# A change to a kernel

A Trainium2 kernel in raw Bass. Each change is traced through the code before it is run; then its result is given, and at the end why.

## The inputs

From the reference program:

~~~python
D_MODEL = 1024
BATCH = 1
SEQ = 256
DEPTH = 2
DEC_BATCH = 8
DEC_SEQ = 4
PAST_LEN = 256
PAGE_SIZE = 128
HEAD_DIM = 64
BLK = 128
ROPE_THETA = 10000.0
LN_EPS = 1e-5
RMS_EPS = 1e-6
TINY = 1e-30
ALPHA = (2 * DEPTH) ** 0.25
BETA = (8 * DEPTH) ** -0.25
N_EVEN = (DEPTH + 1) // 2
N_ODD = DEPTH // 2
HG_HEADS = 8
HG_DK = 64
HG_DV = 64
HG_CHUNK = 64
NSA_HEADS = 8
NSA_KV_HEADS = 2
NSA_GROUP = NSA_HEADS // NSA_KV_HEADS
CMP_BLOCK = 32
SEL_BLOCK = 64
SEL_RATIO = SEL_BLOCK // CMP_BLOCK
SEL_TOPN = 8
SEL_FORCE = 1e4
NSA_WINDOW = 512
EVEN_SPLITS = (HG_HEADS * HG_DK, HG_HEADS * HG_DK, HG_HEADS * HG_DV, HG_HEADS * HG_DV,
               NSA_HEADS * HEAD_DIM, 2 * NSA_KV_HEADS * HEAD_DIM, 2 * NSA_KV_HEADS * HEAD_DIM,
               2 * NSA_KV_HEADS * HEAD_DIM, 3 * NSA_HEADS)
EVEN_IN = sum(EVEN_SPLITS)
EVEN_MIX = HG_HEADS * HG_DV + NSA_HEADS * HEAD_DIM
DIL_HEADS = 16
DIL_CONFIGS = ((128, 1), (512, 4), (2048, 16))
DIL_MAX_WINDOW = 2048
PEER_HEADS = 8
~~~

The reference program's inputs, by name, type and shape:

~~~text
x_prompt: float32 [1, 256, 1024]
x_sample: float32 [8, 4, 1024]
state_hgrn: float32 [1, 8, 8, 64, 64]
cache_cmp_kv: float32 [1, 20, 128, 2, 2, 64]
cache_slc_kv: float32 [1, 20, 128, 2, 2, 64]
cache_win_kv: float32 [1, 8, 256, 2, 2, 64]
cache_dil_kv: float32 [1, 8, 256, 2, 16, 64]
page_table: int32 [8, 2]
hg_gamma: float32 [3, 512]
even_w_in: float32 [1, 1024, 3352]
even_w_out: float32 [1, 1024, 1024]
hg_norm_g: float32 [1, 512]
nsa_cmp_pe: float32 [1, 32, 2, 64]
odd_w_in: float32 [1, 1024, 3072]
odd_w_out: float32 [1, 1024, 1024]
ln_mix_g: float32 [2, 1024]
ln_mix_b: float32 [2, 1024]
peer_w_q: float32 [2, 1024, 2048]
peer_sub_keys: float32 [2, 8, 2, 128, 128]
peer_u: float32 [2, 16384, 1024]
peer_v: float32 [2, 16384, 1024]
ln_ffn_g: float32 [2, 1024]
ln_ffn_b: float32 [2, 1024]
~~~

## The kernel

This version passes the check below. Parts that the changes do not touch are left out, as marked.

~~~python
from contextlib import ExitStack
import numpy as np
import concourse.bass as bass
from concourse import mybir
F32 = mybir.dt.float32
U32 = mybir.dt.uint32
I32 = mybir.dt.int32
ALU = mybir.AluOpType
ACT = mybir.ActivationFunctionType
AX = mybir.AxisListType.X
D = 1024
KC = D // 128
SEQ = 256
DEC_B, DEC_T = 8, 4
NS = DEC_B * DEC_T
PAST = 256
PAGE = 128
NPG = PAST // PAGE
NTOK = SEQ + NS
ROWS = (128, 128, NS)
TILES = len(ROWS)
DEPTH = 2
ALPHA = float((2 * DEPTH) ** 0.25)
LN_EPS, RMS_EPS, TINY = 1e-5, 1e-6, 1e-30
HD = 64
SCALE = HD ** -0.5
HG = 8
KV, GR = 2, 4
NBLK = PAST // 32
MASKED = -1e30
LEAST = -1e28
HEADS = 16
HP = HEADS // 2
DIL = ((128, 1), (512, 4), (2048, 16))
PH, PK, NK = 8, 16, 128
EXPERTS = NK * NK
SLOTS = PH * PK
# ... lines 38 to 43 left out
V0, G0, Q0, CMP0, SLC0, WIN0, GATE0, EVEN_ROWS = 0, 512, 1024, 1536, 1792, 2048, 2304, 2328
def shape_constants():
    half = HD // 2
    inv = np.float32(10000.0) ** (-np.arange(half, dtype=np.float32) / np.float32(half))
# ... lines 48 to 55 left out
        count = np.zeros(dist.shape, np.float32)
# ... lines 57 to 60 left out
    causal = np.zeros((128, 2, SEQ), np.float32)
    dil_mask = np.zeros((128, 2, SEQ), np.float32)
    dil_count = np.zeros((128, 2, SEQ), np.float32)
    cmp_mask = np.zeros((128, 2, NBLK), np.float32)
    for t in range(2):
        seen, count = reach(p + 128 * t, np.arange(SEQ))
# ... lines 67 to 71 left out
    seen, count = reach(PAST + tok % DEC_T, np.concatenate([np.arange(PAST), PAST + np.arange(NS) % DEC_T]))
    own = np.concatenate([np.ones((128, PAST), bool), tok[:, None] // DEC_T == np.arange(NS)[None] // DEC_T], 1)
    new_causal = np.where(seen & own, 0, MASKED).astype(np.float32)
# ... lines 75 to 82 left out
    parts = dict(
        ident=np.eye(128), cos=cos, sin=sin, causal=causal, dil_mask=dil_mask, dil_count=dil_count,
        cmp_mask=cmp_mask, new_causal=new_causal, new_mask=new_mask, new_count=new_count,
        batch_cols=batch_cols, batch_rows=batch_rows, pool=pool, mean32=np.full((128, NBLK), 1 / 32), fold=fold,
        iota16=np.broadcast_to(np.arange(PK), (128, PK)), row=p[:, None],
    )
    at, cols = {}, []
# ... lines 90 to 92 left out
        at[name] = (n, a.shape[1:])
# ... lines 94 to 97 left out
CONST, CONST_AT, LEVEL_MASKS = shape_constants()
class Steps:
    def __init__(self, k, eng, name):
        self.sem, self.eng, self.n = k.sem(name), eng, 0
# ... lines 102 to 107 left out
        self.nc, self.ctx, self.serial, self.stage_sems = nc, ctx, 0, []
        self.stored, self.n_stored = nc.alloc_semaphore("stored"), 0
        self.side, self.side_set, self.side_sems, self.side_taken, self.hold_side_set = False, 0, {}, [], False
        self.dve_steps = Steps(self, nc.vector, "dve_steps")
# ... lines 112 to 114 left out
        self.ps = ctx.enter_context(nc.psum_tensor("ps", [128, 8, 512], F32))
    def sem(self, name, role=None):
# ... lines 117 to 141 left out
        self.dve_steps.n = 0
        self.dve_steps.sem = self.sem("dve_steps")
    def sbuf(self, name, shape, dt=F32, ctx=None):
        self.serial += 1
        return (ctx or self.ctx).enter_context(self.nc.sbuf_tensor(f"{name}_{self.serial}", shape, dt))
    def c(self, name):
        n, shape = CONST_AT[name]
        size = int(np.prod(shape))
        flat = self.const[:, n:n + size]
        if len(shape) == 2:
            return flat.rearrange("p (a b) -> p a b", b=shape[1])
        return flat
    def bank(self, b):
        return self.ps[:, b, :]
def bc(ap, axis, n):
    ap = ap.unsqueeze(axis)
    shape = list(ap.shape)
    shape[axis] = n
    return ap.broadcast_to(shape)
COL0 = (NS, NS + 128, 0)
SMP = slice(0, NS)
def cols(t):
    return slice(COL0[t], COL0[t] + ROWS[t])
# ... lines 165 to 169 left out
        def _(sp):
            sp.dma_start(k.const[:, :], const).then_inc(loaded, 16)
            sp.dma_start(k.x[:, 0:2, :], x_prompt.rearrange("o (t p) d -> p (o t) d", p=128)).then_inc(loaded, 16)
            sp.dma_start(k.x[0:NS, 2, :], x_sample.rearrange("b t d -> (b t) d")).then_inc(loaded, 16)
            sp.wait_ge(loaded, 48)
class Stage:
    def __init__(self, k, ticks, weight=1.0):
        self.ticks, self.parts, self.sems, self.done = ticks, {}, k.take_side_sems(), []
        self.weights = [weight] * ticks
    def on(self, engine):
        def keep(part):
            self.parts[engine] = part
        return keep
    def run(self, name, eng):
        count = 0
# ... lines 185 to 195 left out
        def _(pe):
            for stage in stages:
                for _ in stage.run("tensor", pe):
                    pass
        @block.vector
        def _(dve):
            for stage in stages:
                for _ in stage.run("vector", dve):
                    pass
        @block.scalar
        def _(act):
            for stage in scalar or stages:
                for _ in stage.run("scalar", act):
                    pass
        @block.gpsimd
        def _(pool):
            for stage in stages:
                if "gpsimd" in stage.parts:
                    stage.parts["gpsimd"](pool)
        @block.sync
        def _(sp):
            for part in ("early loads", "sync"):
                for stage in stages:
                    if part in stage.parts:
                        stage.parts[part](sp)
            for stage in following:
                stage.parts.pop("early loads")(sp)
def chain_ticks(stages, name, eng, ended):
    for n, stage in enumerate(stages):
# ... lines 225 to 233 left out
        at = 0.0
        for stage in stages:
# ... lines 236 to 240 left out
        parts = [chain_ticks(stages, engine, eng, ended[i]) for i, stages in enumerate(chains)]
# ... lines 242 to 248 left out
        def _(pe):
            both("tensor", pe)
        @block.vector
        def _(dve):
            both("vector", dve)
        @block.scalar
        def _(act):
            both("scalar", act)
        @block.gpsimd
        def _(pool):
            for stages in chains:
                for stage in stages:
                    if "gpsimd" in stage.parts:
                        stage.parts["gpsimd"](pool)
        @block.sync
        def _(sp):
            for what, part in loads:
                if isinstance(what, int):
                    sp.wait_ge(ended[what], 3 * part)
                else:
                    what.parts[part](sp)
            if await_stores:
                k.wait_for_stores(sp)
def lasting(stage, us):
    total = sum(stage.weights)
    stage.weights = [w * us / total for w in stage.weights]
    return stage
ALL_BANKS = tuple(range(8))
SIDE_BANKS = tuple(range(2, 8))
def transposes(k, name, groups, banks=ALL_BANKS, loads=(), early=False, waits=()):
    nc, nb = k.nc, len(banks)
    turned, v_out, s_out, loaded = [k.sem(name, n) for n in ("turned", "v_out", "s_out", "loaded")]
    ident = k.c("ident")
    stage = Stage(k, len(groups) + 1, 1.5)
    stage.read = [(turned, len(groups))]
    sizes = [(srcs[0].shape[0], int(np.prod(srcs[0].shape[1:]))) for srcs, _ in groups]
    outs = ((v_out, nc.vector.tensor_copy), (s_out, nc.scalar.copy))
    stage.done = [(outs[side][0], len(range(side, len(groups), 2))) for side in range(2)]
    def out_view(i):
        (rows, width), (srcs, dst) = sizes[i], groups[i]
# ... lines 289 to 293 left out
    def _(sp):
        for dst, src in loads:
            sp.dma_start(dst, src).then_inc(loaded, 16)
# ... lines 297 to 300 left out
        for sem, n in waits:
            pe.wait_ge(sem, n)
        for i, (srcs, dst) in enumerate(groups):
# ... lines 304 to 313 left out
        done, copy = outs[side]
# ... lines 315 to 324 left out
    groups = []
# ... lines 326 to 331 left out
    nc, nb, slots = k.nc, len(banks), wbuf.shape[1]
# ... lines 333 to 339 left out
    ticks = []
# ... lines 341 to 344 left out
    stage = Stage(k, len(ticks), 1.0)
    stage.weights = [0.4 if tick[0][3] == 2 else 1.0 for tick in ticks]
    def load(sp, i):
        j, half = loads[i]
# ... lines 349 to 351 left out
    def _(sp):
        for i in range(slots):
            load(sp, i)
    @stage.on("sync")
    def _(sp):
        for i in range(slots, len(loads)):
            sp.wait_ge(half_done, 2 * n_t * loads[i - slots][0] + 2 * n_t - 1 + loads[i - slots][1])
            load(sp, i)
    @stage.on("tensor")
    def _(pe):
        for tick in ticks:
# ... lines 363 to 383 left out
        for tick in ticks:
# ... lines 385 to 400 left out
    nc, slots, r = k.nc, wbuf.shape[1], ROWS[t]
# ... lines 402 to 404 left out
    pieces, ticks, jobs, after = [], [], [], []
    for at, width in groups:
        n_j, n_c = width // 512, 2048 // width
        base = len(jobs)
        jobs += [(base + j, at // 512 + j) for j in range(n_j)]
        for c0 in range(0, KC, n_c):
# ... lines 411 to 416 left out
    for at, base, n_j, done in after:
# ... lines 418 to 420 left out
    stage = Stage(k, len(ticks), 1.0)
    def load(sp, i):
        c0, n_c, at, width = pieces[i]
# ... lines 424 to 426 left out
    def _(sp):
        for i in range(slots):
            load(sp, i)
    @stage.on("sync")
    def _(sp):
        for i in range(slots, len(pieces)):
            sp.wait_ge(piece_done, i - slots + 1)
            load(sp, i)
# ... lines 435 to 437 left out
        for tick in ticks:
# ... lines 439 to 453 left out
        for tick in ticks:
# ... lines 455 to 464 left out
    nc, slots = k.nc, wbuf.shape[1]
# ... lines 466 to 468 left out
    pieces, ticks, after = [], [], []
    for g, (at, width) in enumerate(groups):
        n_c = 2048 // width
        for c0 in range(0, KC, n_c):
# ... lines 473 to 478 left out
    stage = Stage(k, len(ticks), 1.4)
    def load(sp, i):
        c0, n_c, at, width = pieces[i]
# ... lines 482 to 484 left out
    def _(sp):
        for i in range(slots):
            load(sp, i)
    @stage.on("sync")
    def _(sp):
        for i in range(slots, len(pieces)):
            sp.wait_ge(piece_done, i - slots + 1)
            load(sp, i)
# ... lines 493 to 495 left out
        for tick in ticks:
# ... lines 497 to 513 left out
        for tick in ticks:
# ... lines 515 to 527 left out
    turned, v_out, s_out = [k.sem(name, n) for n in ("turned", "v_out", "s_out")]
    stage = Stage(k, 2, 1.5)
    sides = ((v_out, nc.vector.tensor_copy), (s_out, nc.scalar.copy))
    @stage.on("tensor")
    def _(pe):
        for m in range(4):
            last = nc.tensor.transpose(k.bank(banks[m // 2])[:, 128 * (m % 2):128 * (m % 2 + 1)], rows[:, 128 * m:128 * (m + 1)],
                                       k.c("ident"))
            if m % 2:
                last.then_inc(turned, 1)
        yield
        yield
    def take_out(eng, side):
        done, copy = sides[side]
        yield
        eng.wait_ge(turned, side + 1)
        for first, n, dst in outs:
# ... lines 545 to 555 left out
    stage = Stage(k, 1, 2.5)
    @stage.on("vector")
    def _(dve):
        rotate(k, qk[:, :], qk[:, :], (2, 128), HEADS // 2, tmp)
        nc.vector.memset(k.pad[:, :], 0.0).then_inc(rotated, 1)
        yield
    @stage.on("sync")
    def _(sp):
        sp.wait_ge(rotated, 1)
        dst = out_s[0].rearrange("b t x h d -> (b t) x (h d)")
        for j in range(2):
            k.store(sp, dst[:, 0, 512 * j:512 * (j + 1)], qk[NS * (2 + j):NS * (3 + j), :])
        k.store(sp, dst[:, 1, :], val[0:NS, 2, :])
        k.wait_for_stores(sp)
    return stage
def project_cols(k, name, w, n, outT, wbuf, toks=(slice(0, NTOK),), banks=ALL_BANKS, by=("vector", "scalar")):
    nc, nb, slots = k.nc, len(banks), wbuf.shape[1]
# ... lines 573 to 580 left out
    stage = Stage(k, 2 * n_cols + 1, 0.7 + n_tok / 256)
# ... lines 582 to 584 left out
    def _(sp):
        for j in range(slots):
            load(sp, j)
    @stage.on("sync")
    def _(sp):
        for j in range(slots, n // 256):
            sp.wait_ge(product, 2 * (j - slots + 1))
            load(sp, j)
# ... lines 593 to 612 left out
        for _ in range(2):
# ... lines 614 to 625 left out
        stage.on(engine)(lambda eng, side=side, engine=engine: take_out(eng, side, outs[side], copies[engine]))
# ... lines 627 to 630 left out
    stage = Stage(k, 1)
    ident = k.c("ident")
# ... lines 633 to 658 left out
        copy = nc.scalar.copy
# ... lines 660 to 674 left out
    nc, step = k.nc, k.dve_steps
# ... lines 676 to 680 left out
    nc, step = k.nc, k.dve_steps
# ... lines 682 to 684 left out
    nc, step = k.nc, k.dve_steps
    step(nc.vector.tensor_tensor(z, z, gain, ALU.mult))
    step(nc.vector.tensor_tensor(out, z, bias, ALU.add))
def project_out_and_norm(k, name, catT, w_piece, gain, bias, w, gb, z, stats, tiles=(0, 1, 2), banks=ALL_BANKS, before_loads=()):
    nc, slots = k.nc, w.shape[1]
# ... lines 690 to 693 left out
    per = [len(w_piece(i, w[:, 0])) for i in range(pieces)]
    stage = Stage(k, pieces * n_t * 2 + 3 * n_t, 1.2)
# ... lines 696 to 698 left out
    def bank(n, h):
        return k.bank(banks[2 * n + h])
    def load(sp, i):
        for dst, src in w_piece(i, w[:, i % slots]):
            sp.dma_start(dst, src).then_inc(landed[i % slots], 16)
    @stage.on("early loads")
    def _(sp):
        for sem, n in before_loads:
            sp.wait_ge(sem, n)
        for i in range(slots):
            load(sp, i)
    @stage.on("sync")
    def _(sp):
        sp.dma_start(gb[:, 0, :], gain.partition_broadcast(128)).then_inc(row_landed, 16)
        sp.dma_start(gb[:, 1, :], bias.partition_broadcast(128)).then_inc(row_landed, 16)
        for i in range(slots, pieces):
            sp.wait_ge(used, i - slots + 1)
            load(sp, i)
# ... lines 717 to 734 left out
        for _ in range(3 * n_t):
# ... lines 736 to 738 left out
        for _ in range(pieces * n_t * 2):
# ... lines 740 to 761 left out
        for _ in range(pieces * n_t * 2):
# ... lines 763 to 777 left out
    nc, step = k.nc, k.dve_steps
    t, r = tile_rows
    half = HD // 2
# ... lines 781 to 783 left out
    parts = tmp if isinstance(tmp, list) else [tmp[:, i] for i in range(4)]
# ... lines 785 to 791 left out
def attention(k, name, items, bufs, pairs=(0, 2), turn_banks=(4, 5), before_scores=(), before_values=()):
    nc, step = k.nc, k.dve_steps
    n_items = len(items)
    prob, probT, small = bufs
    scored, masked, expd, ready, turned, copied, summed, left = [
        k.sem(name, s) for s in ("scored", "masked", "expd", "ready", "prob_turned", "copied", "summed", "left")]
# ... lines 798 to 802 left out
    def scores(i):
        if i < n_items:
            count = len(items[i]["scores"])
            for at in range(0, count, 3):
                ticks.append([("scores", i, at, min(at + 3, count))])
    def mask_and_exp(i):
        if i < n_items:
            ticks.append([("mask", i), ("exp", i)])
# ... lines 811 to 827 left out
    def view(i):
        it = items[i]
        return prob[0:it["rows"], i % 3, 0:it["groups"] * it["n"]].rearrange("p (g n) -> p g n", n=it["n"])
# ... lines 831 to 842 left out
    def _(pe):
        def scores(i, a, b):
            if a == 0 and i == 0:
                for sem, n in before_scores:
                    pe.wait_ge(sem, n)
            if a == 0 and i >= 2:
                pe.wait_ge(masked, i - 1)
            for p0, pn, c0, cn, lhsT, rhs, start, stop in items[i]["scores"][a:b]:
                last = nc.tensor.matmul(score_bank(i)[p0:p0 + pn, c0:c0 + cn], lhsT, rhs, start=start, stop=stop)
            if b == len(items[i]["scores"]):
                last.then_inc(scored, 1)
        def turn(r):
            i, j = rounds[r]
            it = items[i]
            pe.wait_ge(ready, i + 1)
            if r >= n_tb:
                pe.wait_ge(copied, r - n_tb + 1)
            k0, kn, _ = it["parts"][j]
# ... lines 861 to 863 left out
            last.then_inc(turned, 1)
        def values(r, a, b):
            i, j = rounds[r]
            k0, kn, mms = items[i]["parts"][j]
            if a == 0:
# ... lines 869 to 871 left out
                pe.wait_ge(copied, r + 1)
                before = sum(1 for n in leaving if n < i)
                if j == 0 and before:
                    pe.wait_ge(left, before)
            for out, lhsT, pick, start, stop in mms[a:b]:
                last = nc.tensor.matmul(out, lhsT, pick(probT[0:kn, r % 2, :]), start=start, stop=stop, skip_group_check=True)
            if b == len(mms):
                last.then_inc(summed, 1)
# ... lines 880 to 889 left out
    def _(dve):
        def mask_and_top(i):
            it = items[i]
            g, n, r = it["groups"], it["n"], it["rows"]
            dve.wait_ge(scored, i + 1)
            if i >= 3:
                dve.wait_ge(turned, rounds_of[i - 3][-1] + 1)
            apart = it.get("apart", n)
            sc = score_bank(i)[0:r, 0:g * apart].rearrange("p (g n) -> p g n", n=apart)[:, :, 0:n]
# ... lines 899 to 903 left out
            nc.vector.tensor_scalar(low(i), top(i), LEAST, -SCALE, ALU.max, ALU.mult).then_inc(masked, 1)
        def normalise(i):
            it = items[i]
            g, n = it["groups"], it["n"]
            dve.wait_ge(expd, i + 1)
# ... lines 909 to 915 left out
            nc.vector.tensor_tensor(view(i), view(i), bc(inv(i), 2, n), ALU.mult).then_inc(ready, 1)
        for tick in ticks:
            for what, *rest in tick:
                if what == "mask":
                    mask_and_top(*rest)
                elif what == "normalise":
                    normalise(*rest)
                elif what == "leave" and rest[0] in leaving:
                    i = rest[0]
                    dve.wait_ge(summed, rounds_of[i][-1] + 1)
                    for dst, src in items[i]["leave"]:
                        last = nc.vector.tensor_copy(dst, src)
                    last.then_inc(left, 1)
            yield
    @stage.on("scalar")
    def _(act):
        def exps(i):
            act.wait_ge(masked, i + 1)
            for g in range(items[i]["groups"]):
                one = view(i)[:, g, :]
                total = {} if items[i]["count"] is not None else dict(accum_out=den(i)[:, g:g + 1])
                last = nc.scalar.activation(one, one, ACT.Exp, bias=low(i)[:, g:g + 1], scale=SCALE, **total)
            last.then_inc(expd, 1)
        def copy(r):
            i, j = rounds[r]
            it = items[i]
            kn, w = it["parts"][j][1], (it["groups"] - 1) * 128 + it["rows"]
            act.wait_ge(turned, r + 1)
            if r >= 2:
                act.wait_ge(summed, r - 1)
            nc.scalar.copy(probT[0:kn, r % 2, 0:w], k.bank(turn_banks[r % n_tb])[0:kn, 0:w]).then_inc(copied, 1)
        for tick in ticks:
            for what, *rest in tick:
                if what == "exp":
                    exps(*rest)
                elif what == "copy":
# ... lines 952 to 957 stand in the diff
        self.ticks = sum(stage.ticks for stage in stages)
        self.weights = [w for stage in stages for w in stage.weights]
        self.sems = [sem for stage in stages for sem in stage.sems]
        self.parts = {}
        for part in ("early loads", "sync"):
            having = [stage.parts[part] for stage in stages if part in stage.parts]
            if having:
                self.parts[part] = lambda sp, having=having: [load(sp) for load in having]
    def run(self, name, eng):
        for stage in self.stages:
            yield from stage.run(name, eng)
def attention_buffers(k, name, width, turned, ctx, items=3):
    return (k.sbuf(name + "_prob", [128, items, width], ctx=ctx), k.sbuf(name + "_probT", [128, 2, turned], ctx=ctx),
            k.sbuf(name + "_small", [128, 4, 3, 4], ctx=ctx))
class StateInputs:
# ... lines 973 to 982 left out
def recurrence(k, h, hT, inputs, fin, norm_g, state_prompt, state_sample, rows, beside, cache_loads):
    nc, step = k.nc, k.dve_steps
    C4 = 4
    pT = hT[:, 0:C4, :]
# ... lines 987 to 991 left out
    with ExitStack() as ctx:
# ... lines 993 to 1000 left out
        small = k.sbuf("hg_small", [128, 48], ctx=ctx)
        q_b = k.sbuf("hg_q_b", [128, C4, DEC_B, NS], ctx=ctx)
# ... lines 1003 to 1005 left out
        def _(pe):
            pe.wait_ge(inputs.landed, 16 * inputs.loads)
            nc.tensor.transpose(k.bank(0)[:, 0:12], inputs.gamma[:, :], k.c("ident")[0:12, 0:12]).then_inc(s["gamma_turned"], 1)
            for _ in range(gate_stage.ticks):
                yield
        @gate_stage.on("scalar")
        def _(act):
            nc.scalar.activation(sg[:, :, :], hT[:, :, :], ACT.Sigmoid).then_inc(s["sigmoid"], 1)
            yield
            act.wait_ge(s["bounds_diff"], 1)
            nc.scalar.activation(small[:, 16:28], small[:, 16:28], ACT.Exp).then_inc(s["bounds_exp"], 1)
            for _ in range(gate_stage.ticks - 1):
                yield
        @gate_stage.on("vector")
        def _(dve):
# ... lines 1021 to 1024 left out
            nc.vector.tensor_tensor(small[:, 16:28].rearrange("p (r c) -> p r c", c=4),
                                    small[:, 0:12].rearrange("p (r c) -> p r c", c=4),
                                    bc(small[:, 12:16], 1, 3), ALU.subtract).then_inc(s["bounds_diff"], 1)
# ... lines 1028 to 1052 left out
        def _(pe):
            for n, t in places:
                if n:
                    pe.wait_ge(factors[t], n)
                for hd in range(HG):
                    p = slice(64 * (hd % 2), 64 * (hd % 2) + 64)
                    dst = k.bank(2 * t + hd % 2)[0:ROWS[t], (hd // 2) * ROWS[t]:(hd // 2 + 1) * ROWS[t]]
                    last = nc.tensor.matmul(dst, key[p, hd // 2, cols(t)], pT[p, hd // 2, cols(t)], start=True, stop=True,
                                            skip_group_check=True)
# ... lines 1062 to 1074 left out
        def _(dve):
# ... lines 1076 to 1078 left out
            for n, t in places:
# ... lines 1080 to 1088 left out
                if n == 0:
                    nc.vector.tensor_tensor(pT[:, :, a:b], pT[:, :, a:b], fT[:, :, a:b], ALU.mult).then_inc(factors[t], 1)
# ... lines 1091 to 1178 left out
        def _(sp):
            sp.wait_ge(s["state_ready"], C4)
            k.store(sp, state_prompt[0, 0].rearrange("(c e) k v -> (e k) c v", e=2), fin[:, :, :])
            for c in range(C4):
                dst = state_sample[0, :, 2 * c:2 * c + 2].rearrange("b h k v -> (h k) b v")
                k.store(sp, dst, s0[:, c])
# ... lines 1185 to 1192 left out
        def _(sp):
            sp.dma_start(g[:, :], norm_g.partition_broadcast(128)).then_inc(row, 16)
# ... lines 1195 to 1263 left out
        def _(sp):
            sp.dma_start(self.pages[:, :], a["page_table"].rearrange("b n -> (b n)").partition_broadcast(128)).then_inc(self.pages_in, 16)
            sp.dma_start(self.pe[:, :], a["nsa_cmp_pe"][0].rearrange("r h d -> r (h d)")).then_inc(self.pe_in, 16)
            state_inputs.load(k, sp, a["hg_gamma"], a["state_hgrn"])
        @stage.on("vector")
        def _(dve):
            dve.wait_ge(self.pages_in, 16)
            step(nc.vector.tensor_copy(self.pages_f[:, :], self.pages[:, :]))
            step(nc.vector.tensor_scalar(self.pages_f[:, :], self.pages_f[:, :], float(PAGE), k.c("row"), ALU.mult, ALU.add))
            nc.vector.tensor_copy(self.index[:, :], self.pages_f[:, :]).then_inc(self.index_ready, 1)
            yield
# ... lines 1275 to 1279 left out
        def _(sp):
            for b in range(DEC_B):
                sp.dma_start(self.rows["win"][:, b], a["cache_win_kv"][0, b].rearrange("(n p) x h d -> p n (x h d)", p=128))\
                  .then_inc(self.window_in, 16)
# ... lines 1284 to 1293 left out
class SparseAttention:
# ... lines 1295 to 1306 left out
    def prepare(self, k, outs, ctx):
        nc, step = k.nc, k.dve_steps
        (cmp_p, cmp_s, slc_p, slc_s, win_p, win_s) = outs
        h, qn, gates, gates_s, qT, kT, kc, vc, kTs = (self.h, self.qn, self.gates, self.gates_s, self.qT, self.kT, self.kc, self.vc,
                                                      self.kTs)
        cache, pe_sb = self.caches.rows, self.caches.pe
# ... lines 1313 to 1318 left out
        def _(sp):
            sp.wait_ge(rotated, 1)
            for at, prompt, sample in ((CMP0, cmp_p, cmp_s), (SLC0, slc_p, slc_s), (WIN0, win_p, win_s)):
                k.store(sp, prompt[0, 0].rearrange("(t p) x h d -> p t (x h d)", p=128), h[:, 0:2, at:at + 256])
                k.store(sp, sample[0].rearrange("b t x h d -> (b t) (x h d)"), h[0:NS, 2, at:at + 256])
        @turned_round.on("scalar")
        def _(act):
            for t, r in enumerate(ROWS):
                src = h[0:r, t, Q0:Q0 + 512].rearrange("p (kv g d) -> p g kv d", kv=KV, g=GR)
                dst = qn[0:r, t, :].rearrange("p (g kv d) -> p g kv d", kv=KV, g=GR)
                nc.scalar.copy(dst, src).then_inc(regrouped, 1)
            for t, r in enumerate(ROWS):
                nc.scalar.activation(gates[0:r, t, :], h[0:r, t, GATE0:GATE0 + 24], ACT.Sigmoid).then_inc(gate_done, 1)
# ... lines 1332 to 1334 left out
        def _(dve):
# ... lines 1336 to 1345 left out
            for g in range(GR):
                src = gates[0:NS, 2, :].rearrange("p (a g) -> p a g", g=GR)[:, :, g]
# ... lines 1348 to 1350 left out
        groups = []
# ... lines 1352 to 1360 left out
        turn = transposes(k, "nsa", groups, (6, 7), waits=((self.caches.gathered["slc"], 16 * DEC_B * NPG),
# ... lines 1362 to 1365 left out
        rounds = ((0, 4), (4, 7), (7, 9))
        @pool_stage.on("tensor")
        def _(pe):
# ... lines 1369 to 1371 left out
            pe.wait_ge(self.caches.gathered["cmp"], 16 * DEC_B * NPG)
            for n, (first, end) in enumerate(rounds):
                if n == 2:
                    pe.wait_ge(pooled_out, 1)
                for i in range(first, end):
# ... lines 1377 to 1382 left out
                    for t in range(NPG):
                        last = mm(vv, pool[:, t, :], raw(t)[:, 128:256], start=(t == 0), stop=(t == NPG - 1))
# ... lines 1385 to 1388 left out
        def _(dve):
            dve.wait_ge(pooled, 1)
            nc.vector.tensor_copy(vc[:, 0:4, :].rearrange("p i d -> p (i d)"), k.bank(7)[0:NBLK, :]).then_inc(pooled_out, 1)
# ... lines 1392 to 1395 left out
            nc.vector.tensor_copy(vc[:, 4:7, :].rearrange("p i d -> p (i d)"), k.bank(6)[0:NBLK, 128:512])
            nc.vector.tensor_copy(vc[:, 7:9, :].rearrange("p i d -> p (i d)"), k.bank(7)[0:NBLK, 0:256])
            step(nc.vector.tensor_copy(kc[:, :, :], k.bank(6)[:, 0:NBLK * (1 + DEC_B)].rearrange("p (i c) -> p i c", c=NBLK)))
            yield
        return [lasting(turned_round, 16), lasting(pool_stage, 20), lasting(turn, 16)]
    def attend(self, k, catT, outer):
        nc = k.nc
        h, gates, gates_s, qT, kT, kc, vc, kTs = self.h, self.gates, self.gates_s, self.qT, self.kT, self.kc, self.vc, self.kTs
        cache = self.caches.rows
        q_b = {n: k.sbuf("q_b" + n, [128, DEC_B, GR, NS], ctx=outer) for n in ("nope", "rope")}
        q_new = k.sbuf("q_new", [128, GR, NS], ctx=outer)
        spread, queries_spread = Stage(k, 1), k.sem("queries_spread")
        @spread.on("vector")
        def _(dve):
            nc.vector.tensor_copy(q_new[:, :, :], qT["rope"][:, :, SMP])
            for n in ("nope", "rope"):
                for g in range(GR):
                    last = nc.vector.tensor_tensor(q_b[n][:, :, g, :], bc(qT[n][:, g, SMP], 1, DEC_B), k.c("batch_cols"), ALU.mult)
# ... lines 1414 to 1464 stand in the diff
    stage = Stage(k, 4 * len(tiles), 2.5)
    @stage.on("vector")
    def _(dve):
        for n, t in enumerate(tiles):
            r = ROWS[t]
            for at in (0, 512, 1024, 1536):
                rotate(k, qk[0:r, n, at:at + 512], qk[0:r, n, at:at + 512], (t, r), HEADS // 2, tmp)
                if at == 1536:
                    nc.vector.memset(k.pad[:, :], 0.0).then_inc(rotated, 1)
                yield
    @stage.on("sync")
    def _(sp):
        for n, t in enumerate(tiles):
            sp.wait_ge(rotated, n + 1)
            dst = out_s[0].rearrange("b t x h d -> (b t) x (h d)") if t == 2 else \
                out_p[0, 0, 128 * t:128 * (t + 1)].rearrange("p x h d -> p x (h d)")
            k.store(sp, dst[:, 0, :], qk[0:ROWS[t], n, D:2 * D])
            k.store(sp, dst[:, 1, :], val[0:ROWS[t], t, :])
        k.wait_for_stores(sp)
    return stage
def dilated_prompt(k, name, t, qT, kT, val, catT, bufs, pairs, turn_banks, out_bank):
    items = []
    nk = 128 * (t + 1)
    for q4 in range(HEADS // 4):
        head = [4 * q4 + g for g in (0, 2, 1, 3)]
        parts = []
        for j in range(t + 1):
            parts.append((128 * j, 128, [
                (k.bank(out_bank)[64 * (head[g] % 2):64 * (head[g] % 2) + 64, 128 * (g % 2):128 * (g % 2 + 1)],
                 val[:, j, HD * head[g]:HD * (head[g] + 1)], (lambda pT, g=g: pT[:, 128 * g:128 * (g + 1)]),
                 j == 0 and g % 2 == 0, j == t) for g in range(4)]))
        items.append(dict(
            rows=128, groups=4, n=nk, apart=SEQ, mask=k.c("dil_mask")[:, t, 0:nk], count=k.c("dil_count")[:, t, 0:nk], gate=None,
            scores=[(0, 128, g * SEQ, nk, qT[64 * (hd % 2):64 * (hd % 2) + 64, hd // 2, cols(t)],
                     kT[64 * (hd % 2):64 * (hd % 2) + 64, hd // 2, NS:NS + nk], True, True) for g, hd in enumerate(head)],
            parts=parts,
            leave=[(catT[:, 2 * q4:2 * q4 + 2, cols(t)], k.bank(out_bank)[:, 0:256].rearrange("p (c q) -> p c q", q=128))]))
    return attention(k, name, items, bufs, pairs, turn_banks)
def dilated_sample(k, name, q4, cache, qT, kT, val, catT, cached, q_b, before, ctx, banks, pairs, turn_banks, out_bank):
    nc = k.nc
    kTs = k.sbuf(name + "_kTs", [128, 2, DEC_B, PAST], ctx=ctx)
    bufs = attention_buffers(k, name, PAST + NS, 128, ctx, 1)
    kv = cached
    loads = [[(kv[:, x, b], cache[0, b, :, x, 4 * q4:4 * q4 + 4].rearrange("(n p) h d -> p n (h d)", p=128)) for b in range(DEC_B)]
             for x in range(2)]
    groups = []
# ... lines 1511 to 1516 left out
    values_in, spread_done = k.sem(name, "values_in"), k.sem(name, "queries_spread")
    spread = Stage(k, 1)
# ... lines 1519 to 1521 left out
    def _(sp):
        for sem, n in before.stages[0].read if before else ():
            sp.wait_ge(sem, n)
        load_keys(sp)
    @spread.on("early loads")
    def _(sp):
        for sem, n in before.stages[2].read if before else ():
            sp.wait_ge(sem, n)
        for dst, src in loads[1]:
            sp.dma_start(dst, src).then_inc(values_in, 16)
    @spread.on("vector")
    def _(dve):
        if q4 == 0:
            k.dve_steps(nc.vector.memset(q_b[:, :, :, :, :], 0.0))
        for c in range(2):
            for e, p in enumerate(each):
                last = nc.vector.tensor_tensor(q_b[p, c, :, e, :], bc(qT[p, 2 * q4 + c, SMP], 1, DEC_B), k.c("batch_cols")[p], ALU.mult)
        last.then_inc(spread_done, 1)
        yield
    scores, new, old = [], [], [[] for _ in range(NPG)]
# ... lines 1542 to 1554 left out
    item = dict(rows=128, groups=1, n=PAST + NS, mask=k.c("new_mask"), count=k.c("new_count"), gate=None, scores=scores, parts=parts,
                leave=[(catT[p, 2 * q4:2 * q4 + 2, SMP], out[p, :, e, :]) for e, p in enumerate(each)])
# ... lines 1557 to 1562 left out
def route(k, name, layer, t, qT, keysT, slots, gate, xs, ctx, bank0, routed=None, own=None):
# ... lines 1564 to 1566 left out
    val = k.sbuf(name + "_val", [128, HC, PK], ctx=ctx)
# ... lines 1568 to 1576 left out
    scored, copied, less, expd = [k.sem(name, n) for n in ("scored", "scores_out", "less_top", "expd")]
# ... lines 1578 to 1594 left out
    def _(pe):
        for i in range(HC):
            last = nc.tensor.matmul(k.bank(bank0 + i // 4)[0:r, 128 * (i % 4):128 * (i % 4 + 1)], qT[:, i, own or cols(t)],
                                    keysT[:, i, :], start=True, stop=True, skip_group_check=True)
            if i % 8 == 7:
                last.then_inc(scored, 1)
# ... lines 1601 to 1605 left out
    def _(act):
        for _ in range(SCORE_TICKS):
            yield
        for n in range(COPY_TICKS):
            if by_scalar:
                act.wait_ge(scored, n + 1)
                copy_out(nc.scalar.copy, 2 * n).then_inc(copied, 1)
# ... lines 1613 to 1616 left out
        nc.scalar.activation(e[0:r], e[0:r], ACT.Exp).then_inc(expd, 1)
# ... lines 1618 to 1698 left out
VISITS = ((0, 0), (0, 2), (0, 1), (1, 0), (1, 1), (1, 2))
# ... lines 1700 to 1918 left out
        def _(pool):
            experts.pool(pool)
        @block.tensor
        def _(pe):
            both("tensor", pe)
        @block.vector
        def _(dve):
            both("vector", dve)
        @block.scalar
        def _(act):
            both("scalar", act)
# ... lines 1930 to 2055 left out
            def _(sp):
                k.wait_for_stores(sp)
# ... lines 2058 to 2135 left out
~~~

## The check

Each version is built for the chip and then run in the instruction-level simulator with its race detector on. The run must end, and the outputs must be finite and agree with the reference within bounds. A version can fail by a data race, a semaphore race, a deadlock, NaN or inf, wrong values, a read of memory that it has not written, or a refusal by the build. The simulator fills memory that was never written with NaN and refuses most reads of bytes that still belong to an earlier tile.

## Change 1, to the kernel above

~~~diff
--- before.py
+++ after.py
@@ -952,6 +952,167 @@
                     copy(*rest)
             yield
     return stage
+def paired_attention(k, name, items, bufs, before_scores=()):
+    nc, step = k.nc, k.dve_steps
+    n_items = len(items)
+    prob, probT, small = bufs
+    slots = probT.shape[1]
+    scored, masked, expd, ready, turned, copied, summed, left = [
+        k.sem(name, s) for s in ("scored", "masked", "expd", "ready", "prob_turned", "copied", "summed", "left")]
+    rounds, sets, set_of_round, rounds_of, sets_of = [], [], {}, {}, {}
+    for i, it in enumerate(items):
+        rounds_of[i], sets_of[i] = [], []
+        for s, (k0, kn, parts, mms) in enumerate(it["sets"]):
+            mine = []
+            for groups in parts:
+                set_of_round[len(rounds)] = len(sets)
+                rounds_of[i].append(len(rounds))
+                mine.append(len(rounds))
+                rounds.append((i, k0, kn, groups))
+            sets_of[i].append(len(sets))
+            sets.append((i, kn, mine, mms))
+    leaving = [i for i, it in enumerate(items) if it["leave"]]
+    ticks = []
+    def scores(i, half=None):
+        if i < n_items:
+            count = len(items[i]["scores"])
+            mid = count // 4 * 2
+            a, b = {None: (0, count), 0: (0, mid), 1: (mid, count)}[half]
+            for at in range(a, b, 4):
+                ticks.append([("scores", i, at, min(at + 4, b))])
+    def mask_and_exp(i):
+        if i < n_items:
+            ticks.append([("mask", i), ("exp", i)])
+    def turn(s):
+        for r in sets[s][2]:
+            ticks.append([("turn", r), ("copy", r)])
+    for i in range(2):
+        scores(i)
+        mask_and_exp(i)
+    for i in range(n_items):
+        ticks.append([("normalise", i)])
+        scores(i + 2, 0)
+        turn(sets_of[i][0])
+        scores(i + 2, 1)
+        mask_and_exp(i + 2)
+        for s in sets_of[i]:
+            if s != sets_of[i][-1]:
+                turn(s + 1)
+            count = len(sets[s][3])
+            for at in range(0, count, 8):
+                ticks.append([("values", s, at, min(at + 8, count))])
+        ticks.append([("leave", i)])
+    stage = Stage(k, len(ticks), 1.0)
+    def view(i):
+        it = items[i]
+        return prob[:, i % 3, 0:it["groups"] * it["n"]].rearrange("p (g n) -> p g n", n=it["n"])
+    def score_banks(i):
+        return k.ps[:, 2 * (i % 2):2 * (i % 2) + 2, :].rearrange("p a b -> p (a b)")
+    def stat(i, which):
+        return small[:, which, i % 3, 0:items[i]["groups"]]
+    @stage.on("tensor")
+    def _(pe):
+        def scores(i, a, b):
+            if a == 0 and i == 0:
+                for sem, n in before_scores:
+                    pe.wait_ge(sem, n)
+            if a == 0 and i >= 2:
+                pe.wait_ge(masked, i - 1)
+            for c0, cn, lhsT, rhs, start, stop in items[i]["scores"][a:b]:
+                last = nc.tensor.matmul(score_banks(i)[:, c0:c0 + cn], lhsT, rhs, start=start, stop=stop)
+            if b == len(items[i]["scores"]):
+                last.then_inc(scored, 1)
+        def turn(r):
+            i, k0, kn, groups = rounds[r]
+            pe.wait_ge(ready, i + 1)
+            if r >= 2:
+                pe.wait_ge(copied, r - 1)
+            for at, g in enumerate(groups):
+                last = nc.tensor.transpose(k.bank(4 + r % 2)[0:kn, at * 128:at * 128 + 128], view(i)[:, g, k0:k0 + kn],
+                                           k.c("ident"))
+            last.then_inc(turned, 1)
+        def values(s, a, b):
+            i, kn, mine, mms = sets[s]
+            if a == 0:
+                pe.wait_ge(copied, mine[-1] + 1)
+                before = sum(1 for n in leaving if n < i)
+                if s == sets_of[i][0] and before:
+                    pe.wait_ge(left, before)
+            for out, lhsT, nth, pick, start, stop in mms[a:b]:
+                last = nc.tensor.matmul(out, lhsT, pick(probT[0:kn, mine[nth] % slots, :]), start=start, stop=stop,
+                                        skip_group_check=True)
+            if b == len(mms):
+                last.then_inc(summed, 1)
+        for tick in ticks:
+            for what, *rest in tick:
+                if what == "scores":
+                    scores(*rest)
+                elif what == "turn":
+                    turn(*rest)
+                elif what == "values":
+                    values(*rest)
+            yield
+    @stage.on("vector")
+    def _(dve):
+        def mask_and_top(i):
+            it = items[i]
+            g, n = it["groups"], it["n"]
+            dve.wait_ge(scored, i + 1)
+            if i >= 3:
+                dve.wait_ge(turned, rounds_of[i - 3][-1] + 1)
+            sc = score_banks(i)[:, 0:g * it["apart"]].rearrange("p (g n) -> p g n", n=it["apart"])[:, :, 0:n]
+            if it["mask"] is None:
+                step(nc.vector.tensor_copy(view(i), sc))
+            else:
+                step(nc.vector.tensor_tensor(view(i), sc, bc(it["mask"], 1, g), ALU.add))
+            step(nc.vector.tensor_reduce(stat(i, 0), view(i), AX, ALU.max))
+            nc.vector.tensor_scalar(stat(i, 1), stat(i, 0), LEAST, -SCALE, ALU.max, ALU.mult).then_inc(masked, 1)
+        def normalise(i):
+            it = items[i]
+            g, n = it["groups"], it["n"]
+            dve.wait_ge(expd, i + 1)
+            step(nc.vector.tensor_scalar(stat(i, 2), stat(i, 2), TINY, None, ALU.max))
+            step(nc.vector.reciprocal(stat(i, 3), stat(i, 2)))
+            inv = stat(i, 3).rearrange("p (a b) -> p a b", a=KV)
+            step(nc.vector.tensor_tensor(inv, inv, it["gate"], ALU.mult))
+            nc.vector.tensor_tensor(view(i), view(i), bc(stat(i, 3), 2, n), ALU.mult).then_inc(ready, 1)
+        for tick in ticks:
+            for what, *rest in tick:
+                if what == "mask":
+                    mask_and_top(*rest)
+                elif what == "normalise":
+                    normalise(*rest)
+                elif what == "leave" and rest[0] in leaving:
+                    i = rest[0]
+                    dve.wait_ge(summed, sets_of[i][-1] + 1)
+                    for dst, src in items[i]["leave"]:
+                        last = nc.vector.tensor_copy(dst, src)
+                    last.then_inc(left, 1)
+            yield
+    @stage.on("scalar")
+    def _(act):
+        def exps(i):
+            act.wait_ge(masked, i + 1)
+            for g in range(items[i]["groups"]):
+                one = view(i)[:, g, :]
+                last = nc.scalar.activation(one, one, ACT.Exp, bias=stat(i, 1)[:, g:g + 1], scale=SCALE,
+                                            accum_out=stat(i, 2)[:, g:g + 1])
+            last.then_inc(expd, 1)
+        def copy(r):
+            i, k0, kn, groups = rounds[r]
+            act.wait_ge(turned, r + 1)
+            if r >= slots:
+                act.wait_ge(summed, set_of_round[r - slots] + 1)
+            w = 128 * len(groups)
+            nc.scalar.copy(probT[0:kn, r % slots, 0:w], k.bank(4 + r % 2)[0:kn, 0:w]).then_inc(copied, 1)
+        for tick in ticks:
+            for what, *rest in tick:
+                if what == "exp":
+                    exps(*rest)
+                elif what == "copy":
+                    copy(*rest)
+            yield
+    return stage
 class Joined(Stage):
     def __init__(self, stages):
         self.stages, self.done = stages, stages[-1].done
@@ -1414,51 +1575,62 @@
             last.then_inc(queries_spread, 1)
             yield
         items = []
+        halves = [slice(64 * kv, 64 * kv + 64) for kv in range(KV)]
+        prompt_gates = lambda t, br, heads: gates[:, t, :].rearrange("p (a k g) -> p a k g", a=3, k=KV)[:, br, :, heads]
+        branches = ((1, "slc", SLC0), (2, "win", WIN0), (0, "cmp", CMP0))
         for t in range(2):
-            bank = 6 + t
-            out = k.bank(bank).rearrange("p (g q) -> p g q", q=128)
-            for br, n in ((1, "slc"), (2, "win"), (0, "cmp")):
-                for kv in range(KV):
-                    p = slice(64 * kv, 64 * kv + 64)
-                    nk = NBLK if n == "cmp" else 128 * (t + 1)
-                    q = qT["nope" if n == "cmp" else "rope"]
-                    keys = kc[p, 0, :] if n == "cmp" else kT[n][p, NS:NS + nk]
-                    base = {"cmp": CMP0, "slc": SLC0, "win": WIN0}[n] + 128
-                    parts = []
-                    for j in range(1 if n == "cmp" else t + 1):
-                        val = vc[:, 0, p] if n == "cmp" else h[:, j, base + 64 * kv:base + 64 * kv + 64]
-                        kn = NBLK if n == "cmp" else 128
-                        parts.append((128 * j, kn, [(k.bank(bank)[p, :], val, lambda pT: pT,
-                                                     n == "slc" and j == 0, n == "cmp")]))
-                    gate = gates[:, t, :].rearrange("p (a k g) -> p a k g", a=3, k=KV)[:, br, kv, :]
-                    leave = [(catT[:, 4:8, cols(t)], out)] if (n, kv) == ("cmp", KV - 1) else []
-                    items.append(dict(
-                        rows=128, groups=GR, n=nk, mask=k.c("cmp_mask")[:, t, :] if n == "cmp" else k.c("causal")[:, t, 0:nk],
-                        scores=[(0, 128, g * nk, nk, q[p, g, cols(t)], keys, True, True) for g in range(GR)],
-                        count=None, gate=gate, parts=parts, leave=leave))
+            out = k.bank(6 + t)
+            for br, n, base in branches:
+                q = qT["nope" if n == "cmp" else "rope"]
+                keys = lambda p: kc[p, 0, :] if n == "cmp" else kT[n][p, NS:NS + 128 * (t + 1)]
+                value = lambda j, p: vc[:, 0, p] if n == "cmp" else h[:, j, base + 128 + p.start:base + 128 + p.stop]
+                nk = NBLK if n == "cmp" else 128 * (t + 1)
+                apart = max(nk, 128)
+                per = 512 // apart
+                for first in range(0, GR, per):
+                    scores = [(512 * kv + apart * g, nk, q[p, first + g, cols(t)], keys(p), True, True)
+                              for g in range(per) for kv, p in enumerate(halves)]
+                    to = slice(128 * first, 128 * (first + per))
+                    begin, end = n == "slc", n == "cmp"
+                    if per == GR:
+                        sets = [(0, min(nk, 128), [range(0, GR), range(GR, 2 * GR)],
+                                 [(out[p, to], value(0, p), kv, lambda pT: pT, begin, end) for kv, p in enumerate(halves)])]
+                    else:
+                        sets = [(128 * j, 128, [range(0, 2 * per)],
+                                 [(out[p, to], value(j, p), 0, lambda pT, kv=kv: pT[:, 128 * per * kv:128 * per * (kv + 1)],
+                                   begin and j == 0 and first == 0, False) for kv, p in enumerate(halves)])
+                                for j in range(t + 1)]
+                    leave = [(catT[:, 4:8, cols(t)], out.rearrange("p (g q) -> p g q", q=128))] if n == "cmp" else []
+                    items.append(dict(groups=KV * per, n=nk, apart=apart, scores=scores, sets=sets, leave=leave,
+                                      mask=k.c("cmp_mask")[:, t, :] if n == "cmp" else k.c("causal")[:, t, 0:nk],
+                                      gate=prompt_gates(t, br, slice(first, first + per))))
         out = k.bank(6)[:, 0:GR * NS]
-        for br, n in ((1, "slc"), (2, "win"), (0, "cmp")):
-            for kv in range(KV):
-                p = slice(64 * kv, 64 * kv + 64)
-                nk = NBLK if n == "cmp" else PAST + NS
-                qb = q_b["nope" if n == "cmp" else "rope"]
-                keys = (lambda b: kc[p, 1 + b, :]) if n == "cmp" else (lambda b: kTs[n][p, b, :])
-                width = NBLK if n == "cmp" else PAST
-                scores = [(0, 128, 0, width, qb[p, b].rearrange("p g t -> p (g t)"), keys(b), b == 0, b == DEC_B - 1) for b in range(DEC_B)]
-                own = lambda b: (lambda pT: pT[:, 0:128].rearrange("p (g t) -> p g t", t=NS)[:, :, DEC_T * b:DEC_T * (b + 1)])
-                dst = lambda b: out[p, :].rearrange("p (g t) -> p g t", t=NS)[:, :, DEC_T * b:DEC_T * (b + 1)]
-                base = {"cmp": CMP0, "slc": SLC0, "win": WIN0}[n] + 128 + 64 * kv
-                if n == "cmp":
-                    parts = [(0, NBLK, [(dst(b), vc[:, 1 + b, p], own(b), False, True) for b in range(DEC_B)])]
-                else:
-                    scores.append((0, 128, PAST, NS, q_new[p].rearrange("p g t -> p (g t)"), kT[n][p, SMP], True, True))
-                    parts = [(PAST, NS, [(out[p, :], h[0:NS, 2, base:base + 64], lambda pT: pT[:, 0:128], n == "slc", False)])]
-                    parts += [(128 * j, 128, [(dst(b), cache[n][:, b, j, 128 + 64 * kv:192 + 64 * kv], own(b), False, False)
-                                              for b in range(DEC_B)]) for j in range(NPG)]
-                leave = [(catT[:, 4:8, SMP], out.rearrange("p (g t) -> p g t", t=NS))] if (n, kv) == ("cmp", KV - 1) else []
-                items.append(dict(rows=128, groups=1, n=nk, mask=None if n == "cmp" else k.c("new_causal"), scores=scores, count=None,
-                                  gate=gates_s[:, KV * br + kv:KV * br + kv + 1], parts=parts, leave=leave))
-        alone(k, spread, attention(k, "nsa", items, attention_buffers(k, "nsa", 1024, 512, outer), before_scores=[(queries_spread, 1)]))
+        own = lambda kv, b: (lambda pT: pT[:, 128 * kv:128 * (kv + 1)].rearrange("p (g t) -> p g t", t=NS)[:, :, DEC_T * b:DEC_T * (b + 1)])
+        dst = lambda p, b: out[p, :].rearrange("p (g t) -> p g t", t=NS)[:, :, DEC_T * b:DEC_T * (b + 1)]
+        for br, n, base in branches:
+            qb = q_b["nope" if n == "cmp" else "rope"]
+            keys = (lambda p, b: kc[p, 1 + b, :]) if n == "cmp" else (lambda p, b: kTs[n][p, b, :])
+            nk, width = (NBLK, NBLK) if n == "cmp" else (PAST + NS, PAST)
+            scores = [(512 * kv, width, qb[p, b].rearrange("p g t -> p (g t)"), keys(p, b), b == 0, b == DEC_B - 1)
+                      for b in range(DEC_B) for kv, p in enumerate(halves)]
+            if n == "cmp":
+                sets = [(0, NBLK, [range(KV)], [(dst(p, b), vc[:, 1 + b, p], 0, own(kv, b), False, True)
+                                                for b in range(DEC_B) for kv, p in enumerate(halves)])]
+            else:
+                scores += [(512 * kv + PAST, NS, q_new[p].rearrange("p g t -> p (g t)"), kT[n][p, SMP], True, True)
+                           for kv, p in enumerate(halves)]
+                value = lambda p: slice(base + 128 + p.start, base + 128 + p.stop)
+                sets = [(PAST, NS, [range(KV)], [(out[p, :], h[0:NS, 2, value(p)], 0, lambda pT, kv=kv: pT[:, 128 * kv:128 * (kv + 1)],
+                                                  n == "slc", False) for kv, p in enumerate(halves)])]
+                sets += [(128 * j, 128, [range(KV)], [(dst(p, b), cache[n][:, b, j, 128 + p.start:128 + p.stop], 0, own(kv, b), False, False)
+                                                      for b in range(DEC_B) for kv, p in enumerate(halves)]) for j in range(NPG)]
+            leave = [(catT[:, 4:8, SMP], out.rearrange("p (g t) -> p g t", t=NS))] if n == "cmp" else []
+            items.append(dict(groups=KV, n=nk, apart=512, scores=scores, sets=sets, leave=leave,
+                              mask=None if n == "cmp" else k.c("new_causal"),
+                              gate=gates_s[:, KV * br:KV * (br + 1)].rearrange("p (k o) -> p k o", o=1)))
+        bufs = (k.sbuf("nsa_prob", [128, 3, 1024], ctx=outer), k.sbuf("nsa_probT", [128, 4, 512], ctx=outer),
+                k.sbuf("nsa_small", [128, 4, 3, KV * GR], ctx=outer))
+        alone(k, spread, paired_attention(k, "nsa", items, bufs, [(queries_spread, 1)]))
 def rotate_and_store(k, name, qk, val, tiles, out_p, out_s, tmp):
     nc = k.nc
     rotated = k.sem(name, "rotated")
~~~

### Trace

1. The hunks in order.
- Hunk 1 adds `paired_attention`. It touches `prob` slots `i % 3`, `probT` slots `r % slots`, `small`, score banks 0/1 or 2/3 by `i % 2`, turn banks 4 and 5, and the same eight semaphore roles as `attention`. Items now carry `sets`, each one `(k0, kn, parts, mms)`.
- Hunk 2a rebuilds the prompt items so that both KV halves share one item. The names are `halves`, `prompt_gates`, `branches`, `apart`, `per` and `first`; outputs go to banks 6 and 7.
- Hunk 2b rebuilds the sample items with `groups=KV`, `apart=512` and output in bank 6.
- Hunk 2c allocates prob [128,3,1024], probT [128,4,512] and small [128,4,3,8], and runs `paired_attention` through `alone`.

2. Item list by hand.
- t=0: slc and win have nk=128, apart=128, per=4. cmp has nk=8, apart=128, per=4. These are items 0, 1, 2, all through the `per == GR` arm, one set of two rounds each: sets 0 to 2, rounds 0 to 5.
- t=1: slc has nk=256, apart=256, per=2, so first=0 and first=2 give items 3 and 4, each with sets j=0 and j=1 of one round. win gives items 5 and 6 the same way. cmp has nk=8, apart=128, per=4 and gives item 7.
- Sample: items 8, 9, 10.

3. Score layout. For per=4 the offset is `512 * kv + 128 * g`, and for per=2 it is `512 * kv + 256 * g`. The DVE reads `0:g * apart`, which is 8*128=1024 or 4*256=1024, over two banks. Each matmul stays in one bank. Does the kv pair, running in two row groups, collide? kv=0 writes the even bank and kv=1 the odd bank, so different row tiles never share a bank. The sample scores use 512*kv + 0:256 and +256:288, again one bank per half. There `start` at b=0 clears the bank's bits, b=1 to 7 accumulate, and the own-token columns start only after b=7 has finished in program order. Clearing the bits then does no damage. Closed by the column split.

4. Score chunks. `mid = count // 4 * 2` gives 4 for count 8, 2 for count 4, 8 for count 16 and 8 for count 18. The halves cover 0:mid and mid:count, and `b == len(...)` is met once per item. Hence `scored` rises once per item.

5. Score-bank reuse. `pe.wait_ge(masked, i - 1)` for item 2 needs masked>=1, so item 0 has been read out of banks 0/1. For item 10 it needs 9, which means item 8 has been read. Prob slot reuse: item 3 waits for `turned` past the last round of item 0, which is 2. Both close.

6. Turn and copy. `turn(r)` waits `copied >= r - 1` for r>=2, so bank `4 + r % 2` has been copied out for round r-2. `copy(r)` for r>=4 waits `summed >= set_of_round[r-4] + 1`. Round 4 needs summed 1 (set 0, item 0), issued before item 2's turns. Round 7 (set 4) is issued before set 3's values and needs set_of_round[3]=1, so summed 2, already issued by then. In the sample, a round needs the set four rounds back, also earlier in PE order. Is there a cycle? None, since every awaited matmul stands earlier in tick order.

7. Output banks. `leaving` is items 2, 7, 10. Item 3 waits left>=1 and item 8 waits left>=2, so bank 6 has been emptied before the sample overwrites it. At t=1 slc, `begin and j == 0 and first == 0` starts columns 0:256 and clears the whole bank for each half; first=2 then finds clear bits in columns 256:512 and overwrites, which the Trainium skill's PSUM page gives as a working idiom. The two halves lie in different quadrants, so one start does not clear the other.

8. Normalise. `stat(i, 3)` split with a=KV is [128,2,4], [128,2,2] or [128,2,1]. The gate slices `[:, br, :, heads]` and `gates_s[...]` viewed as `(k o)` have the same shapes. The `small` width of 8 covers groups 8, and each `step` line orders the DVE chain. No fault here.

9. Closures. Which names do lambdas read late? `keys(p)` and `value(j, p)` are called while the item is being built, so n, t and base are current. `own(kv, b)` binds its arguments by the outer call. `lambda pT: pT` reads nothing. The remaining one is in the `else` arm:
`lambda pT, kv=kv: pT[:, 128 * per * kv:128 * per * (kv + 1)]`.
kv is bound as a default, but `per` is not. It is a variable of `attend`, looked up when `pick` runs.

10. When does `pick` run? In `values`: `pick(probT[0:kn, mine[nth] % slots, :])`, inside the tensor part of the stage. The stage is handed over only by `alone(k, spread, paired_attention(...))`, after all the item loops. The last assignment of `per` is at t=1, n="cmp": apart = max(8,128) = 128, so per = 512 // 128 = 4. Nothing in the sample loop reassigns it. Therefore per reads as 4 for items 3 to 6, which were built with per=2.

11. Item 3, set 3, kv=0, at emission: the output is `out[p, to]` with `to` built eagerly as slice(0, 256), so [64, 256]. The moving operand is pT[:, 0:512], [128, 512]. The matmul therefore has 256 output columns and 512 moving columns. For kv=1 the slice is pT[:, 512:1024] on an axis of length 512 (`probT` is [128,4,512], one slot selected), entirely past its end.

12. Would something mask this? The intended slices are 0:256 and 256:512, matching round width `128 * len(groups)` = 512 from `range(0, 2 * per)`, which was evaluated eagerly with 2. The round itself is right; only the pick is wrong. Python closures give no other value, since the comprehensions do not make their own `per`. The sample's `lambda pT, kv=kv: pT[:, 128 * kv:128 * (kv + 1)]` has no `per` and stays legal.

13. Space: probT grows from 2 to 4 slots of 2 KiB, so 4 KiB per partition, plus 192 bytes in `small` (4*3*4 more elements of 4 bytes). The total cannot be formed, as the other allocations are left out.

14. Weighing. Semaphores, banks and slots close in steps 3 to 8. The late-bound `per` is certain on every schedule and is met while instructions are being emitted: the first value matmul of item 3 has mismatched free sizes, and the next one takes a slice outside the tile. The kernel is therefore expected to stop in the builder, before any simulated result. Should the builder let both operands through, the remaining routes are an out-of-bounds access or wrong values, which rank lower.

Verdict before the run: the build refuses it (chance of passing: 3 in 100).

### Result

The version was refused by the build.

~~~text
AssertionError: matmul output free dimension mismatch: expected 512 (rhs free dimension), but got 256
  line 198, in _: for _ in stage.run("tensor", pe):
  line 186, in run: for _ in self.parts[name](eng):
  line 1053, in _: values(*rest)
  line 1042, in values: last = nc.tensor.matmul(out, lhsT, pick(probT[0:kn, mine[nth] % slots, :]), start=start, stop=stop,
~~~

## Trying a fix

Steps 9 to 11 found this: the 512 is the rhs free dimension from `128 * per * (kv + 1)` with `per` read late as 4, and the 256 is `out[p, to]`, built with 2. The repair must freeze `per` beside `kv`; no other printed pick reads it.

~~~diff
--- before.py
+++ after.py
@@ -1598,5 +1598,5 @@
                     else:
                         sets = [(128 * j, 128, [range(0, 2 * per)],
-                                 [(out[p, to], value(j, p), 0, lambda pT, kv=kv: pT[:, 128 * per * kv:128 * per * (kv + 1)],
+                                 [(out[p, to], value(j, p), 0, lambda pT, kv=kv, per=per: pT[:, 128 * per * kv:128 * per * (kv + 1)],
                                    begin and j == 0 and first == 0, False) for kv, p in enumerate(halves)])
                                 for j in range(t + 1)]
~~~

The default is evaluated when items 3 to 6 are built, so the picks become 0:256 and 256:512, equal in width to `out[p, to]` and inside the 512-wide slot. No count, semaphore or buffer changes. The waits on `copied`, `summed` and `left` close for these one-round sets. What remains is a fault the early stop hid: the 4 KiB growth of probT against later left-out allocations, or a numeric slip in the sample items. Passing is likely. Chance of passing: 88 in 100.

The patched version passed the check.

The run confirms the forecast: with `per=per` bound, the build, the race detector and the comparison with the reference all pass; the patched version was not run on a chip. The patch cures the fault for the check, with no wait added and no overlap or part of the change given up. The pass does not say how much space is left beside `probT`, only that the allocations fit.

## Why change 1 failed

The rule is Python's: a default is evaluated when the lambda is made, while any other name from the enclosing function is read when the lambda is called. Before the change the prompt items used `lambda pT: pT`, which reads no loop name, and the sample's `own(b)` bound `b` by a call, so calling `pick` after the loops did no harm.

On a chip. The build refuses this version, so no program exists and nothing reaches a chip.

The trace in hindsight. The verdict before the run was right. Step 10 decided it, by fixing when `pick` runs and what `per` then holds; step 11 turned this into the two widths. The out-of-range kv=1 slice of step 11 was not reached, since the build stopped at an earlier matmul. The pass of the patched version, which changes only this lambda, agrees with steps 3 to 8 on waits, banks and `probT` slots, and settles for the check the space sum that step 13 could not form.

To carry over. When a change stores lambdas in a list built inside loops and calls them after the loops, check each loop-dependent name in the body, not only the one bound as a default, and compute the slice width with that name's last value.
